# A change to a kernel

A Trainium2 kernel in Tile. Each change is traced through the code before it is run; then its result is given, and at the end why.

## The inputs

From the reference program:

~~~python
D_MODEL = 2048
BATCH = 1
SEQ = 256
DEPTH = 1
HEAD_DIM = 128
SB_HEADS = 6
SB_BLOCK = 128
DIL_GROUPS = ((128, 1), (512, 4), (2048, 16))
DIL_HEADS_PER_GROUP = 2
DIL_HEADS = DIL_HEADS_PER_GROUP * len(DIL_GROUPS)
GLA_HEADS = 4
GLA_DK = 128
GLA_DV = 256
GLA_GATE_RANK = 16
GLA_GATE_TAU = 16.0
GLA_CHUNK = 64
N_BRANCH = 3
D_FF = -(-8 * D_MODEL // (3 * 256)) * 256
N_MOD = 6
EPS = 1e-6
SB_W = SB_HEADS * HEAD_DIM
DIL_W = DIL_HEADS * HEAD_DIM
DIL_OUT_W = DIL_HEADS_PER_GROUP * HEAD_DIM
GLA_QK_W = GLA_HEADS * GLA_DK
GLA_V_W = GLA_HEADS * GLA_DV
IN_SPLITS = (SB_W, SB_W, SB_W, DIL_W, DIL_W, DIL_W, GLA_QK_W, GLA_QK_W, GLA_V_W, GLA_V_W, GLA_GATE_RANK, N_BRANCH * D_MODEL)
IN_WIDTH = sum(IN_SPLITS)
kernel_name = "hybrid_sb_dilated_gla_adaln_block"
_drawn_inputs = setup_inputs
def setup_inputs(seed: int = 0) -> dict:
    key = jax.random.key(seed)
    ks = jax.random.split(key, 20)
    L, D = DEPTH, D_MODEL
    def normal(k, shape, scale):
        return jax.random.normal(k, shape, jnp.float32) * scale
    return {
        "x": normal(ks[0], (BATCH, SEQ, D), 1.0),
        "c": normal(ks[1], (BATCH, D), 1.0),
        "w_ada": normal(ks[2], (L, D, N_MOD * D), 0.5 * D ** -0.5),
        "b_ada": normal(ks[3], (L, N_MOD * D), 0.02),
        "norm1_gain": 1.0 + normal(ks[4], (L, D), 0.02),
        "norm2_gain": 1.0 + normal(ks[5], (L, D), 0.02),
        "w_in": normal(ks[6], (L, D, IN_WIDTH), D ** -0.5),
        "sb_q_gain": 1.0 + normal(ks[7], (L, HEAD_DIM), 0.02),
        "sb_k_gain": 1.0 + normal(ks[8], (L, HEAD_DIM), 0.02),
        "dil_q_gain": 1.0 + normal(ks[9], (L, HEAD_DIM), 0.02),
        "dil_k_gain": 1.0 + normal(ks[10], (L, HEAD_DIM), 0.02),
        "w_gla_a": normal(ks[11], (L, GLA_GATE_RANK, GLA_QK_W), GLA_GATE_RANK ** -0.5),
        "b_gla_a": normal(ks[12], (L, GLA_QK_W), 0.02),
        "gla_out_gain": 1.0 + normal(ks[13], (L, GLA_DV), 0.02),
        "w_br_sb": normal(ks[14], (L, SB_W, D), SB_W ** -0.5),
        "w_br_dil": normal(ks[15], (L, DIL_OUT_W, D), DIL_OUT_W ** -0.5),
        "w_br_gla": normal(ks[16], (L, GLA_V_W, D), GLA_V_W ** -0.5),
        "w_out": normal(ks[17], (L, D, D), D ** -0.5),
        "w_ffn_in": normal(ks[18], (L, D, 2 * D_FF), D ** -0.5),
        "w_ffn_out": normal(ks[19], (L, D_FF, D), D_FF ** -0.5),
    }
def setup_inputs(seed=0):
    import zlib
    import numpy as np
    out = dict(_drawn_inputs(seed))
    spreads = {}
    factors = {'norm1_gain': 8.0,
     'norm2_gain': 8.0,
     'sb_q_gain': 28.673,
     'sb_k_gain': 30.827,
     'dil_q_gain': 8.0,
     'dil_k_gain': 8.0,
     'w_gla_a': 2.965,
     'b_gla_a': 41.957,
     'gla_out_gain': 8.0}
    for name, (base, spread) in spreads.items():
        noise = np.random.default_rng([zlib.crc32(name.encode()), seed]).standard_normal(out[name].shape)
        drawn = base * np.exp(spread * noise) if base else spread * noise
        out[name] = __import__('jax').numpy.asarray(drawn.astype(out[name].dtype))
    for name, factor in factors.items():
        out[name] = (out[name] * factor).astype(out[name].dtype)
    return out
~~~

## The kernel

This version passes the check below. Parts that the changes do not touch are left out, as marked.

~~~python
from contextlib import ExitStack, contextmanager, nullcontext
import numpy as np
import concourse.bass as bass
import concourse.tile as tile
from concourse import mybir
from concourse.masks import make_identity
from concourse._compat import with_exitstack
F32 = mybir.dt.float32
F32R = mybir.dt.float32r
U8 = mybir.dt.uint8
AF = mybir.ActivationFunctionType
ALU = mybir.AluOpType
AX = mybir.AxisListType
P = 128
T = 256
NT = T // P
D = 2048
KC = D // P
DFF = 5632
NB = 512
EPS = 1e-6
COL_A = 7680
COL_G = 7696
N_SB = 6
N_DIL = 6
N_GLA = 4
SEG_SHIFT1, SEG_SCALE1, SEG_GATE1, SEG_SHIFT2, SEG_SCALE2, SEG_GATE2 = range(6)
RATE_IN, RATE_MID, RATE_FFN = 0.8, 0.6, 0.4
DEFER = 4
AHEAD = 4000
WARM = (22, 43, 10, 3)
FIN = 13
GROUPS = ((0, 3), (3, 7), (7, 11), (11, 16))
PIECES = ((0, 3), (3, 4), (7, 4), (11, 2), (13, 3))
GLA_LEVELS = (1, 2, 4, 8, 16, 32, 64)
NFF = 11
RANK = 16
# ... lines 38 to 58 left out
def trunk(ctx: ExitStack, tc: tile.TileContext, I, out):
    nc = tc.nc
    const = ctx.enter_context(tc.tile_pool(name="const", bufs=1))
    slot = ctx.enter_context(tc.tile_pool(name="slot", bufs=1))
    wp = ctx.enter_context(tc.tile_pool(name="wp", bufs=4))
    sp = ctx.enter_context(tc.tile_pool(name="sp", bufs=3))
    psa = ctx.enter_context(tc.tile_pool(name="psa", bufs=4, space=bass.MemoryType.PSUM))
    psm = ctx.enter_context(tc.tile_pool(name="psm", bufs=4, space=bass.MemoryType.PSUM))
    far = ctx.enter_context(tc.tile_pool(name="far", bufs=1, space=bass.MemoryType.DRAM))
    uid = [0]
    def nm(base):
        uid[0] += 1
        return f"{base}_{uid[0]}"
    def S(tag, shape, dtype=F32):
        return slot.tile(shape, dtype, tag=tag, name=nm(tag))
    def small(shape, dtype=F32, bufs=8):
        return sp.tile(shape, dtype, tag="tiny", name=nm("tiny"), bufs=bufs)
    def scr(shape, dtype=F32):
        return sp.tile(shape, dtype, tag="scr", name=nm("scr"))
    def acc_bank(shape=None):
        return psa.tile(shape or [P, NB], F32, tag="acc", name=nm("acc"))
    def misc_bank(shape):
        return psm.tile(shape, F32, tag="misc", name=nm("misc"))
    @contextmanager
    def prio(offset=AHEAD):
        with tc.high_priority(offset=offset):
            start = tc.cur_priority
            yield
            n = tc.cur_priority - start
        tc.cur_priority += n
    state = {"rate": 0.0}
    bg = []
    after = []
    later = []
    def tick(n):
        state["due"] = state.get("due", 0.0) + n
        while state["due"] >= 1.0:
            state["due"] -= 1.0
            for work in (bg, after):
                if work and next(work[0], "end") == "end":
                    work.pop(0)
    def flush():
        while bg or after:
            tick(1)
    def load_weights(src, k0, k1, b, w=NB, spare=(), ahead=True):
        parts = []
        step = (2 * NB) // w
        with prio() if ahead else nullcontext():
            for ka in range(k0, k1, step):
                n = min(step, k1 - ka)
                raw = raw_tile(src, ka, b, n)
                i = len(spare) - (k1 - ka)
                if i >= 0:
                    hi = S(spare[i], [P, step, w], F32R)
                    lo = S(spare[i + 1], [P, step, w], F32R)
                else:
                    hi, lo = halves_room()
                with tc.issue_after(state["casts_after"]) if "casts_after" in state else nullcontext():
                    halve(hi[:, :n, :], lo[:, :n, :], raw[:, :n, :])
                parts += [(hi[:, i, :], lo[:, i, :]) for i in range(n)]
        return parts
    rooms = {"extra": (), "n": 0}
    def raw_tile(src, ka, b, n=2):
        i = rooms["n"] % (4 + len(rooms["extra"]))
        rooms["n"] += 1
        if i < 4:
            raw = wp.tile([P, 2, NB], F32, tag="raw", name=nm("raw"))
        else:
            raw = S(rooms["extra"][i - 4], [P, 2, NB])
        nc.sync.dma_start(raw[:, :n, :], src[b][:, ka : ka + n, :])
        return raw
    def halves_room():
        return [wp.tile([P, 2, NB], F32R, tag=tag, name=nm(tag), bufs=4) for tag in ("whi", "wlo")]
    def halve(hi, lo, raw):
        nc.scalar.copy(hi, raw)
        state["split"] = in_order(lo, raw, hi.bitcast(F32), op=ALU.subtract)
    def in_order(*args, **kw):
        with tc.issue_after(state["split"].ins) if "ordered" in state else nullcontext():
            return nc.vector.tensor_tensor(*args, **kw)
    def mm3(ps, lh, ll, rh, rl, start, stop, seeded=False):
        nc.tensor.matmul(ps, lh, rh, start=start, stop=False, skip_group_check=seeded)
        nc.tensor.matmul(ps, lh, rl, start=False, stop=False, skip_group_check=seeded)
        state["mm"] = nc.tensor.matmul(ps, ll, rh, start=False, stop=stop, skip_group_check=seeded)
    def block(pss, act, src, k0, k1, b, base=0, w=None, tiles=range(NT), go_on=False, more=False, seeded=False, steps={}):
        if w is None:
            w = load_weights(src, k0, k1, b)
        for k in range(k0, k1):
            if (k - k0) % 2 == 0 and tiles[-1] == NT - 1:
                tick(state["rate"])
            if k - k0 == DEFER and later:
                with tc.issue_after(state["mm"].ins), prio():
                    later.pop()()
            if k in steps:
                with tc.issue_after(state["mm"].ins), prio(2 * AHEAD):
                    steps[k]()
            wh, wl = w[k - k0]
            for t in tiles:
                h, l = act(base + k, t)
                mm3(pss[t], h, l, wh, wl, k == k0 and not go_on, k == k1 - 1 and not more, seeded)
    def split_from_psum(hi, lo, ps):
        nc.scalar.copy(hi, ps)
        nc.vector.tensor_tensor(lo, ps, hi.bitcast(F32), op=ALU.subtract)
    ident = const.tile([P, P], F32, name="ident")
    make_identity(nc, ident)
    made = next(i for i in reversed(nc.cur_bb.bb.instructions) if i.engine == mybir.EngineType.Pool)
    eps_c = const.tile([P, 3], F32, name="eps_c")
    nc.vector.memset(eps_c[:, 2:3], 1.0)
    ones_r = const.tile([P, P], F32R, name="ones_r")
# ... lines 167 to 170 left out
    nc.scalar.preload_act_table_set("natural_log_exp_and_others")
    first = prio(40000)
    first.__enter__()
    def by_chunk(name):
        return I[name].rearrange("o (k p) -> (o k) p", p=P)
    crow = S("H7", [P, P])
    nc.sync.dma_start(crow[0:KC, :], by_chunk("c"))
    c_ps = misc_bank([P, KC])
    c_turn = nc.tensor.transpose(c_ps, crow[:KC, :], ident[:KC, :KC])
    csil = const.tile([P, KC], F32, name="csil")
# ... lines 181 to 184 left out
    nc.vector.tensor_mul(csil, ctmp, c_ps)
    first.__exit__(None, None, None)
    rows = S("H6", [P, P])
    brow = S("H5", [P, P])
    vec = const.tile([P, 58], F32, name="vec")
    bada = const.tile([P, 96], F32, name="bada")
# ... lines 191 to 205 left out
    def turn_vectors():
        cols_ps = misc_bank([P, 64])
        nc.tensor.transpose(cols_ps[:, :58], rows[:58, :], ident[:58, :58])
        nc.scalar.copy(vec, cols_ps[:, :58])
        bada_ps = misc_bank([P, 96])
        state["row_turn"] = nc.tensor.transpose(bada_ps, brow[:96, :], ident[:96, :96])
        nc.scalar.copy(bada, bada_ps)
    def rsqrt_parts(ss, inv_n, shape):
        v = small(shape)
        nc.vector.tensor_scalar(v, ss, inv_n, EPS, op0=ALU.mult, op1=ALU.add)
        y = small(shape)
        nc.scalar.activation(y, v, AF.Ln)
        nc.scalar.activation(y, y, AF.Exp, scale=-0.5)
        z = small(shape)
        nc.vector.scalar_tensor_tensor(z, y, y, v, op0=ALU.mult, op1=ALU.mult)
        nc.vector.tensor_scalar(z, z, -0.5, 1.5, op0=ALU.mult, op1=ALU.add)
        return y, z
    def rsqrt(ss, inv_n, shape):
        v = small(shape)
        nc.vector.tensor_scalar(v, ss, inv_n, EPS, op0=ALU.mult, op1=ALU.add)
        y = small(shape)
        nc.scalar.activation(y, v, AF.Ln)
        nc.scalar.activation(y, y, AF.Exp, scale=-0.5)
        z = small(shape)
        nc.vector.tensor_mul(z, y, y)
        nc.vector.tensor_mul(z, z, v)
        nc.vector.tensor_scalar(z, z, -0.5, 1.5, op0=ALU.mult, op1=ALU.add)
        nc.vector.tensor_mul(y, y, z)
        return y
    w_ada = I["ada_rest"]
    def ada_mac(acc, raw, k):
        c = csil[:, k : k + 1]
        if k == 0:
            nc.vector.tensor_scalar(acc, raw, c, None, op0=ALU.mult)
        else:
            nc.vector.scalar_tensor_tensor(acc, raw, c, acc, op0=ALU.mult, op1=ALU.add)
    ADA_TAGS = ("T4", "T5", "OS0", "OS1", "OS2", "OD")
    mod1 = const.tile([P, 2, KC], F32, name="mod1")
    def ada_group(k0, k1, tags=ADA_TAGS, between=None):
        n = k1 - k0
        sh, sc = mod1[:, 0, k0:k1], mod1[:, 1, k0:k1]
        count = 0
        pieces = -(-n // 4)
        for i in range(pieces):
            a = k0 + n * i // pieces
            m = k0 + n * (i + 1) // pieces - a
            w = m * P
            acc = S("ada", [P, 2, w])
            for k in range(KC):
                with prio():
                    raw = S(tags[count % len(tags)], [P, 2, w])
                    nc.sync.dma_start(raw, I[f"ada_{a}_{m}"][k])
                    with tc.issue_after(state["macs_after"]) if "macs_after" in state else nullcontext():
                        ada_mac(acc, raw, k)
                count += 1
                if k < KC - 1:
                    yield
            if between is not None:
                between()
            with prio():
                c = slice(a - k0, a - k0 + m)
                sums = small([P, 2, m])
                for j in range(2):
                    turned_sums(sums[:, j, :], acc[:, j, :])
                finish_columns(sums[:, 0, :], sh[:, c], SEG_SHIFT1, a)
                finish_columns(sums[:, 1, :], sc[:, c], SEG_SCALE1, a, ROW_N1)
            yield
        gains[GROUPS.index((k0, k1))] = (sh, sc)
    def column_sum(ps, acc):
        return nc.tensor.matmul(ps, acc, ones[:, 0:1], start=True, stop=True)
    def turned_sums(dst, acc, behind=None):
        n = dst.shape[1]
        ps = misc_bank([P, n, P])
        for i in range(n):
            with tc.issue_after(behind) if behind is not None else nullcontext():
                nc.tensor.transpose(ps[:, i, :], acc[:, i * P : (i + 1) * P], ident)
        nc.vector.reduce_sum(dst, ps, axis=AX.X)
    def finish_columns(ps, dst, seg, k0, gain_row=None):
        n = dst.shape[1]
        o = seg * KC + k0
        nc.vector.tensor_tensor(dst, ps, bada[:, o : o + n], op=ALU.add)
        if gain_row is not None:
            g = vec[:, gain_row + k0 : gain_row + k0 + n]
            state["finish"] = nc.vector.scalar_tensor_tensor(dst, dst, 1.0, g, op0=ALU.add, op1=ALU.mult)
    ring = {"tags": ("AR0", "AR1"), "n": 0}
    def araw(shape, dtype=F32):
        ring["n"] += 1
        return S(ring["tags"][ring["n"] % len(ring["tags"])], shape, dtype)
    macs = []
    def mac():
        acc, j, k, raw, done = macs.pop(0)
        with tc.issue_after(state["split"].ins):
            ada_mac(acc[j], raw, k)
        if done is not None:
            after.append(done)
    def ada_segment_steps(acc, seg, done):
        for k in range(KC):
            for j in range(2):
                while len(macs) >= len(ring["tags"]):
                    mac()
                raw = araw([P, 2 * NB])
                c0 = (seg - 2) * D + j * 2 * NB
                with prio():
                    nc.sync.dma_start(raw, w_ada[k * P : (k + 1) * P, c0 : c0 + 2 * NB])
                macs.append((acc, j, k, raw, done if (k, j) == (KC - 1, 1) else None))
                yield
    def last_macs():
        while macs:
            mac()
            yield
    xT = [S(f"T{j}", [P, 4, T]) for j in range(4)]
    xin = [S(f"A{9 + j}", [P, 2, NB]) for j in range(4)]
    def load_x():
        for t in range(NT):
            for hf in range(2):
                nc.sync.dma_start(
                    xin[2 * t + hf].rearrange("p a b -> p (a b)"),
                    I["x"][t * P : (t + 1) * P, hf * 2 * NB : (hf + 1) * 2 * NB],
                )
    def norm1():
        act = nc.scalar.activation
        part = small([P, 2, NT])
        for t in range(NT):
            for hf in range(2):
                junk = S(f"H{t}", [P, 2, NB])
                act(junk, xin[2 * t + hf], AF.Square, accum_out=part[:, hf, t : t + 1])
        v, y, z, r = (small([P, NT]) for _ in range(4))
        col = lambda a, t: a[:, t : t + 1]
        for t in range(NT):
            act(col(v, t), part[:, 0, t : t + 1], AF.Identity, bias=part[:, 1, t : t + 1])
# ... lines 336 to 353 left out
    def keep_warm(n):
        ps = acc_bank()
        for _ in range(n):
            state["warm"] = nc.tensor.matmul(ps, ones_r, wide, start=True, stop=True)
    wide = S("H2", [P, NB], F32R)
    nc.vector.tensor_copy(wide, ones[:, 0:1].to_broadcast([P, NB]))
    hT = ([S(f"H{j}", [P, 4, T], F32R) for j in range(4)], [S(f"H{4 + j}", [P, 4, T], F32R) for j in range(4)])
    def make_h(k, sh, sc, early=False):
        src = xT[k // 4][:, k % 4, :]
        hf = scr([P, T])
        hi = hT[0][k // 4][:, k % 4, :]
        done = nc.scalar.activation(hi, src, AF.Identity, bias=sh, scale=sc)
        state.setdefault("h_first", done)
        state["h_hi"] = done
        if early:
            nc.vector.tensor_scalar(hf, src, sc, sh, op0=ALU.mult, op1=ALU.add)
        else:
            nc.scalar.activation(hf, src, AF.Identity, bias=sh, scale=sc)
        state["h_lo"] = nc.vector.tensor_tensor(hT[1][k // 4][:, k % 4, :], hf, hi.bitcast(F32), op=ALU.subtract)
    def h_at(k, t):
        c = slice(t * P, (t + 1) * P)
        return hT[0][k // 4][:, k % 4, c], hT[1][k // 4][:, k % 4, c]
    w_in = I["w_in"]
    A = [None] * 13
# ... lines 378 to 380 left out
    LAST = len(GROUPS) - 1
    def proj_block(g, b, w=None, carry=False):
        k0, k1 = GROUPS[g]
        go_on = bool(carried)
        pss = carried.pop() if go_on else [acc_bank() for _ in range(NT)]
        seeded = g == LAST and not go_on
# ... lines 387 to 391 left out
        block(pss, h_at, w_in, k0, k1, b, w=w, go_on=go_on, more=carry, seeded=seeded)
# ... lines 393 to 405 left out
    def h_group(g):
        k0, k1 = GROUPS[g]
        sh, sc = gains[g]
        for k in range(k0, k1):
            make_h(k, sh[:, k - k0 : k - k0 + 1], sc[:, k - k0 : k - k0 + 1], g == 0)
    early = []
    def first_group():
        k0, n = GROUPS[0]
        w = n * P
        tags = tuple(f"A{j}" for j in range(9)) + ADA_TAGS
        raws = []
        def load(ks):
            for k in ks:
                raw = S(tags[k % len(tags)], [P, 2, w])
                nc.sync.dma_start(raw, I[f"ada_{k0}_{n}"][k])
                raws.append(raw)
        load(range(0, 3))
        early.extend(load_weights(w_in, 0, 2, orders[0][0], ahead=False))
# ... lines 424 to 441 left out
        def last_mac(q):
            return ada_mac(acc[:, :, chunk(q)], raws[KC - 1][:, :, chunk(q)], KC - 1)
# ... lines 444 to 477 left out
    qg_sb = const.tile([P, 2], F32, name="qgains")
# ... lines 479 to 492 left out
        for _ in nxt:
# ... lines 494 to 510 left out
    def head(c, t):
        return A[c // 4][:, t, (c % 4) * P : (c % 4 + 1) * P]
    def head2(c):
        return A[c // 4][:, :, (c % 4) * P : (c % 4 + 1) * P]
    def heads(b):
        return A[b].rearrange("p t (h d) -> p t h d", d=P)
# ... lines 517 to 519 left out
        places, o = [], 0
        for b, h0, h1, _ in parts:
# ... lines 522 to 530 left out
        for (b, h0, h1, _), c in zip(parts, places):
# ... lines 532 to 536 left out
    def qk_turn(parts, behind=None):
        for b, h0, h1, gain in parts:
            for h in range(h0, h1, 2):
                ps = misc_bank([P, NT, 2, P])
                for t in range(NT):
                    for i in range(2):
                        with tc.issue_after(behind) if behind is not None else nullcontext():
                            nc.tensor.transpose(ps[:, t, i, :], heads(b)[:, t, h + i, :], ident)
                nc.scalar.activation(heads(b)[:, :, h : h + 2, :], ps, AF.Copy, scale=gain(h))
# ... lines 546 to 552 left out
        hi = [o[:, 0] for o in os_]
        lo = [o[:, 1] for o in os_]
        qk_turn(sb_parts, state["mm"].ins)
        both = causal.unsqueeze(1).to_broadcast([P, 2, P])
        def on_diagonal(x):
            d = x.rearrange("p (b c) -> p b c", c=P)[:, 0:3:2, :]
            nc.vector.tensor_mul(d, d, both)
# ... lines 560 to 591 left out
        raw = scr([P, KC, RANK])
# ... lines 593 to 596 left out
        ps = misc_bank([P, T])
# ... lines 598 to 644 left out
        def at(x, h, t):
            return x[:, h * T + t * P : h * T + (t + 1) * P]
        def scatter_diagonal():
            for t in range(NT):
                ps = misc_bank([P, N_GLA, P])
                for h in range(N_GLA):
                    nc.tensor.matmul(ps[:, h, :], at(kT, h, t), at(qT, h, t), start=True, stop=True)
                nc.vector.copy_predicated(
                    sc_same[:, t * N_GLA : (t + 1) * N_GLA, :],
                    lvl[:, len(GLA_LEVELS), :].unsqueeze(1).to_broadcast([P, N_GLA, P]), ps
                )
# ... lines 656 to 694 left out
        def vh(h, t):
            return A[11 + h // 2][:, t, (h % 2) * T : (h % 2 + 1) * T]
# ... lines 697 to 717 left out
    def dilated():
        qk_turn(dil_parts, state["mm"].ins)
        prob = [S(f"T{j}", [P, 2, W3]) for j in range(3)]
        mx = const.tile([P, NT, N_DIL], F32, name="dmax")
        sm = const.tile([P, NT, N_DIL], F32, name="dsum")
# ... lines 723 to 741 left out
        G = lambda x, g: x[:, :, 2 * g : 2 * g + 2]
# ... lines 743 to 752 left out
    def mixture_rows(prob, sm, lse, den, spans):
        G = lambda x, g: x[:, :, 2 * g : 2 * g + 2]
        coef = const.tile([P, NT, N_DIL], F32, name="dcoef")
        for g in range(3):
            nc.vector.tensor_mul(G(coef, g), G(sm, g), den)
        nc.vector.reciprocal(coef, coef)
        nc.vector.tensor_mul(coef, coef, lse)
        for h in range(N_DIL):
            p = prob[h // 2][:, h % 2, :]
            for t, (a, b) in enumerate(spans):
                nc.vector.tensor_scalar(p[:, a:b], p[:, a:b], coef[:, t, h : h + 1], None, op0=ALU.mult)
# ... lines 764 to 782 left out
    def columns(seg, acc):
        for _ in range(4):
            yield
        v = const.tile([P, KC], F32, name=nm("mod2"))
        for i in range(0, KC, 4):
            turned_sums(v[:, i : i + 4], acc[:, i * P : (i + 4) * P], state["mm"].ins)
            yield
        finish_columns(v, v, seg, 0, ROW_N2 if seg == SEG_SCALE2 else None)
        mod2[seg] = v
    def rows_of(name, seg, acc):
# ... lines 793 to 798 left out
        for _ in range(4):
            yield
        for q in quarters:
            ps = misc_bank([P, NB])
            for c in (slice(0, T), slice(T, NB)):
                hl = S("T6", [P, 2, T], F32R)
                hi, lo = hl[:, 0, :], hl[:, 1, :]
                nc.scalar.copy(hi, q[:, c])
                nc.vector.tensor_tensor(lo, q[:, c], hi.bitcast(F32), op=ALU.subtract)
                yield
                yield
                with tc.issue_after(state["mm"].ins):
                    nc.tensor.matmul(ps[:, c], ones_r, hi, start=True, stop=False)
                    nc.tensor.matmul(ps[:, c], ones_r, lo, start=False, stop=True)
            nc.scalar.copy(q, ps)
            yield
        state[name] = quarters
    def halves(acc):
        return [acc[:, : 2 * NB], acc[:, 2 * NB :]]
    def background():
        for seg in (SEG_SHIFT2, SEG_GATE1, SEG_SCALE2):
            if seg == SEG_GATE1:
                acc = [S(f"T{4 + j}", [P, 2 * NB]) for j in range(2)]
                yield from ada_segment_steps(acc, seg, rows_of("gate1", seg, acc))
            else:
                acc = S("ada", [P, D])
                yield from ada_segment_steps(halves(acc), seg, columns(seg, acc))
        yield from last_macs()
    bg.append(background())
    for b in range(0, 3):
# ... lines 829 to 839 left out
    state["rate"] = RATE_MID
    ring["tags"] = ("AR0", "AR1", "KC", "OD")
    rr = []
    for j in range(2):
        pss = [acc_bank() for _ in range(NT)]
        block(pss, h_at, w_in, 0, KC, 13 + j)
        r = S(f"A{j}", [P, NT, NB])
        with prio():
            for t in range(NT):
                nc.scalar.copy(r[:, t, :], pss[t])
        rr.append(r)
        if j == 0:
            groups = dilated()
    gtags = (("A2", "A3", "A4"), ("A7", "A8", "T0"))
    gates = {}
    def gate_block(n, br):
        pss = [acc_bank() for _ in range(NT)]
        block(pss, h_at, w_in, 0, KC, 15 + 4 * br + n)
        g = S(gtags[n % 2][br], [P, NT, NB])
        with prio():
            for t in range(NT):
                if n == 0:
                    nc.scalar.copy(g[:, t, :], pss[t])
                else:
                    nc.scalar.activation(g[:, t, :], pss[t], AF.Sigmoid)
        gates[n, br] = g
    gate_block(0, 0)
    mixture_rows(*groups)
    gate_block(0, 1)
    ring["tags"] = ("AR0", "AR1", "KC", "KD")
    od = mixture(groups[0])
    gate_block(0, 2)
# ... lines 872 to 874 left out
    for j in range(2):
# ... lines 876 to 878 left out
        for t in range(NT):
            o = og[t].rearrange("p h d -> p (h d)")[:, j * NB : (j + 1) * NB]
            nc.vector.tensor_mul(o, o, sg[:, t, :])
    gtag = (("A11", "A12"), ("A5", "A6"))
    for j in range(2):
        hi = S(gtag[0][j], [P, 4, T], F32R)
        lo = S(gtag[1][j], [P, 4, T], F32R)
        for t in range(NT):
            o = og[t].rearrange("p h d -> p (h d)")
            ps = misc_bank([P, 4, P])
            for i in range(4):
                c = 4 * j + i
                nc.tensor.transpose(ps[:, i, :], o[:, c * P : (c + 1) * P], ident)
            for par in range(2):
                gcol = vec[:, ROW_GG + par : ROW_GG + par + 1]
                src = ps[:, par:4:2, :]
                dh = hi[:, par:4:2, t * P : (t + 1) * P]
                dl = lo[:, par:4:2, t * P : (t + 1) * P]
                nc.scalar.activation(dh, src, AF.Copy, scale=gcol)
                nc.vector.scalar_tensor_tensor(dl, src, gcol, dh.bitcast(F32), op0=ALU.mult, op1=ALU.subtract)
        ogT[0].append(hi)
        ogT[1].append(lo)
    def sb_at(k, t):
        c = slice(t * P, (t + 1) * P)
        return sb_hi[k // 2][:, k % 2, c], sb_lo[k // 2][:, k % 2, c]
    def dil_at(k, t):
        c = slice(t * P, (t + 1) * P)
        return od[:, 0, k, c], od[:, 1, k, c]
    def gla_at(k, t):
        c = slice(t * P, (t + 1) * P)
        return ogT[0][k // 4][:, k % 4, c], ogT[1][k // 4][:, k % 4, c]
    ytags = (("A9", "A10"), ("A0", "A1"), ("T1", "T2"), ("A5", "A6"))
    yT = []
    def transpose_split(src, hi, lo, t):
        ps = misc_bank([P, 4, P])
        for i in range(4):
            nc.tensor.transpose(ps[:, i, :], src[:, i * P : (i + 1) * P], ident)
        c = slice(t * P, (t + 1) * P)
        split_from_psum(hi[:, :, c], lo[:, :, c], ps)
    def y_block(n):
        y = S("T3", [P, NT, NB])
        for br, (src, kc, act) in enumerate(
            ((I["w_br_sb"], 6, sb_at), (I["w_br_dil"], 2, dil_at), (I["w_br_gla"], 8, gla_at))
        ):
            pss = [misc_bank([P, NB]) if br == 1 else acc_bank() for _ in range(NT)]
            block(pss, act, src, 0, kc, n)
            with prio():
                for t in range(NT):
                    g = gates[n, br][:, t, :]
# ... lines 928 to 932 left out
        hi = S(ytags[n][0], [P, 4, T], F32R)
        lo = S(ytags[n][1], [P, 4, T], F32R)
        def turn():
            for t in range(NT):
                transpose_split(y[:, t, :], hi, lo, t)
# ... lines 938 to 950 left out
    def y_at(k, t):
        c = slice(t * P, (t + 1) * P)
        return yT[k // 4][0][:, k % 4, c], yT[k // 4][1][:, k % 4, c]
    while "gate1" not in state:
# ... lines 955 to 957 left out
    x2ss = const.tile([P, NT, 4], F32, name="x2ss")
    def residual(n, t, ps):
        xr = x2[n][:, t, :]
        tmp = scr([P, NB])
        nc.vector.tensor_mul(tmp, gate1[n], ps)
        nc.vector.tensor_add(xr, xr, tmp)
        junk = scr([P, NB])
        nc.scalar.activation(junk, xr, AF.Square, accum_out=x2ss[:, t, n : n + 1])
        nc.sync.dma_start(x2_far[:, n, t], xr)
    x2_far = far.tile([P, 4, NT, NB], F32, name="x2_far")
    def turn_x2(n, t):
        ps = misc_bank([P, 4, P])
        for i in range(4):
            nc.tensor.transpose(ps[:, i, :], x2[n][:, t, i * P : (i + 1) * P], ident)
        return ps
    def keep_turned(n):
        for t in range(NT):
            nc.scalar.copy(turned[n][:, :, t * P : (t + 1) * P], turn_x2(n, t))
    def norm2_steps(t):
        ss = small([P, 1])
        nc.vector.reduce_sum(ss, x2ss[:, t, :], axis=AX.X)
        r, r2 = rsqrt_parts(ss, 1.0 / D, [P, 1])
        diag = scr([P, P])
        nc.vector.tensor_scalar(diag, ident, r, r2, op0=ALU.mult, op1=ALU.mult)
        c = slice(t * P, (t + 1) * P)
        got = {}
        def turn():
            got["last"] = turn_x2(3, t)
        def norm():
            ps = misc_bank([P, P])
            nc.tensor.matmul(ps, ones, diag, start=True, stop=True)
            rows = scr([P, P])
            nc.scalar.copy(rows, ps)
            for j in range(KC // 4):
                xs, hf = scr([P, 4, P]), scr([P, 4, P])
                src = turned[j][:, :, c] if j < 3 else got["last"]
                nc.vector.tensor_tensor(xs, src, rows.unsqueeze(1).to_broadcast([P, 4, P]), op=ALU.mult)
                for i in range(4):
                    k = 4 * j + i
                    if i % 2:
                        nc.vector.tensor_scalar(
                            hf[:, i, :], xs[:, i, :], sc2[:, k : k + 1], sh2[:, k : k + 1], op0=ALU.mult, op1=ALU.add
                        )
                    else:
                        nc.scalar.activation(
                            hf[:, i, :], xs[:, i, :], AF.Identity, bias=sh2[:, k : k + 1], scale=sc2[:, k : k + 1]
                        )
                hi = h2[0][j][:, :, c]
                nc.scalar.copy(hi, hf)
                nc.vector.tensor_tensor(h2[1][j][:, :, c], hf, hi.bitcast(F32), op=ALU.subtract)
        return {4: turn, 9: norm}
    h2 = ([S(f"H{j}", [P, 4, T], F32R) for j in range(4)], [S(f"H{4 + j}", [P, 4, T], F32R) for j in range(4)])
    turned = [S(f"A{13 + n}", [P, 4, T]) for n in range(3)]
    for n in range(4):
        xr = S(("A2", "A3", "A4", "A8")[n], [P, NT, NB])
        nc.sync.dma_start(xr, I["x"][:, n * NB : (n + 1) * NB].rearrange("(t p) c -> p t c", p=P))
        x2.append(xr)
    for n in range(3):
        pss = [acc_bank() for _ in range(NT)]
        block(pss, y_at, I["w_out"], 0, KC, n)
        with prio():
            for t in range(NT):
                residual(n, t, pss[t])
        later.append(lambda n=n: keep_turned(n))
    w = load_weights(I["w_out"], 0, KC, 3, spare=("T0", "T3", "OS0", "OS1", "OS2", "OD", "A7", "A11"))
    flush()
    sh2, sc2 = mod2[SEG_SHIFT2], mod2[SEG_SCALE2]
    steps = {8: later.pop()}
    for t in range(NT):
        ps = acc_bank()
        block({t: ps}, y_at, None, 0, KC, 0, w=w, tiles=(t,), steps=steps)
        with prio(2 * AHEAD):
            residual(3, t, ps)
            steps = norm2_steps(t)
    def h2_at(k, t):
        c = slice(t * P, (t + 1) * P)
        return h2[0][k // 4][:, k % 4, c], h2[1][k // 4][:, k % 4, c]
    ftags = ["A0", "A1", "A5", "A6", "A7", "A9", "A10", "A11", "A12", "T0", "T1", "T2", "T3", "T4", "T5",
             "OS0", "OS1", "OS2", "OD", "KD", "H0", "H1"]
    w_ff = I["w_ffn_in"]
    def gate2_bg():
        acc = halves(S("ada", [P, D]))
        yield from ada_segment_steps(acc, SEG_GATE2, rows_of("gate2", SEG_GATE2, acc))
        yield from last_macs()
    state["rate"] = RATE_FFN
    ring["tags"] = ("AR0", "AR1", "KC")
    act = []
    act_sums = []
    LATE = {8: ("KC", "AR0"), 9: ("AR1", "A15")}
    def left_sums(tags, scratch, xh, xl):
        hi, lo = (S(tag, [P, 4, 2, P], F32R) for tag in tags)
        full, raw = S(scratch[0], [P, 4, T]), S(scratch[1], [P, 4, 2, P])
        nc.vector.tensor_tensor(full, xh.bitcast(F32), xl.bitcast(F32), op=ALU.add)
        (a0, a1), (b0, b1) = ([full[:, c : c + 2, t * P : (t + 1) * P] for t in range(NT)] for c in (0, 2))
        nc.vector.tensor_tensor(raw[:, 0], a1, b1, op=ALU.add)
        nc.vector.tensor_tensor(raw[:, 1], raw[:, 0], a0, op=ALU.subtract)
        nc.vector.tensor_tensor(raw[:, 2], a0, a1, op=ALU.subtract)
        nc.vector.tensor_tensor(raw[:, 3], b0, raw[:, 1], op=ALU.subtract)
        nc.scalar.copy(hi, raw)
        nc.vector.tensor_tensor(lo, raw, hi.bitcast(F32), op=ALU.subtract)
        return hi, lo
    def paired(act, sums, places, src, b0, b1, p0, p1, k1):
        (c11, c21), (c12, c22) = p0, p1
        n = len(sums)
        side, held = misc_bank([P, NB]), scr([P, NB])
        def halved(raw):
            hi, lo = halves_room()
            halve(hi, lo, raw)
            return hi, lo
        def differ(x, y, tag=None, into=None):
            d = S(tag, [P, 2, NB]) if into is None else into
            state["split"] = in_order(d, x, y, op=ALU.subtract)
            return d
        with prio():
            raws = {(c, b, g): raw_tile(src, 4 * g + c, b) for c, b in ((0, b0), (0, b1), (2, b1), (2, b0)) for g in range(n)}
            raws = [[raws[c, b, g] for c in (0, 2) for b in (b0, b1)] for g in range(n)]
            t1 = [differ(r[1], r[0], p[0]) for p, r in zip(places, raws)]
            t2 = [differ(r[3], t, p[1]) for p, r, t in zip(places, raws, t1)]
            first = [halved(r[0]) for r in raws] + [halved(t) for t in t1]
            t3 = [differ(r[3], r[1], p[0]) for p, r in zip(places, raws)]
            first += [halved(t) for t in t2] + [halved(r[2]) for r in raws] + [halved(t) for t in t3]
        rest = []
        for q in range(2 * n):
            g, k = q % n, 4 * n + 2 * q
            if q < n:
                with prio():
                    differ(raws[g][2], t2[g], into=t2[g])
            w = load_weights(src, k, k + 2, b0)
            with prio():
                rest.append((w, halved(raws[g][3] if q < n else t2[g])))
        def add(dst):
            with prio(2 * AHEAD):
                nc.vector.tensor_tensor(dst, c21, held, op=ALU.add)
        def times(ps, left, right, g, start=False):
            hi, lo = right
            for i in range(2):
                h, l = left(g, i)
                mm3(ps, h, l, hi[:, i, :], lo[:, i, :], start and i == 0, i == 1, seeded=True)
        def product(ps, left, start=False):
            for g in range(n):
                times(ps, left, first.pop(0), g, start and g == 0)
        total = lambda q: lambda g, i: (sums[g][0][:, q, i, :], sums[g][1][:, q, i, :])
        part = lambda c, t: lambda g, i: act(4 * g + c + i, t)
        product(c11, part(0, 0), True)
        with prio(2 * AHEAD):
            nc.scalar.copy(c21, c11)
        product(side, total(0), True)
        with prio(2 * AHEAD):
            nc.scalar.copy(held, side)
        product(c21, total(1))
        add(c12)
        product(c11, part(2, 0))
        product(c21, total(2))
        add(c22)
        for q, (w, right) in enumerate(rest):
            k = 4 * n + 2 * q
            block(p0, act, None, k, k + 2, 0, w=w, go_on=True, more=True, seeded=True)
            if q < n:
                times(c12, total(3), right, q)
            else:
                times(c21, part(2, 1), right, q - n)
        block(p0, act, src, 8 * n, k1, b0, go_on=True, seeded=True)
    for i in range(NFF):
        pg = [acc_bank() for _ in range(NT)]
        if i == 0:
            w = load_weights(w_ff, 0, KC, 0, spare=("A12", "KD", "A9", "A10", "A0", "A1", "T1", "T2"))
            for t in range(NT):
                block(pg, h2_at, None, 0, KC, 0, w=w, tiles=(t,), steps=steps if t == 0 else {})
            bg.append(gate2_bg())
            pu = [acc_bank() for _ in range(NT)]
        else:
            pu = [acc_bank() for _ in range(NT)]
            state["rate"] = (2 if i < 7 else 4) * RATE_FFN
            paired(h2_at, h2_sums, [("A13", "A14")], w_ff, i, NFF + i, pg, pu, KC)
            state["rate"] = 0.0
            if i in LATE:
                assert not macs
                with prio():
                    act_sums.append(left_sums(LATE[i], ("A13", "A14"), *act[i - min(LATE)]))
        sgs = []
        with prio():
            for t in range(NT):
                sg = scr([P, NB])
                nc.scalar.activation(sg, pg[t], AF.Silu)
                sgs.append(sg)
        if i == 0:
            block(pu, h2_at, w_ff, 0, KC, NFF)
            h2_sums = [left_sums(("A2", "A3"), ("A13", "A14"), h2[0][0], h2[1][0])]
            rooms["extra"] = ("A4", "A8")
            state["ordered"] = True
        else:
            block(pu, h2_at, w_ff, 4, KC, NFF + i, go_on=True, seeded=True)
        hi = S(ftags[2 * i], [P, 4, T], F32R)
        lo = S(ftags[2 * i + 1], [P, 4, T], F32R)
        with prio():
            for t in range(NT):
                nc.vector.tensor_mul(sgs[t], sgs[t], pu[t])
        def turn(sgs=sgs, hi=hi, lo=lo):
            for t in range(NT):
                transpose_split(sgs[t], hi, lo, t)
        later.append(turn)
        act.append((hi, lo))
    x2 = []
    for n in range(4):
        xr = S(f"H{4 + n}", [P, NT, NB])
        nc.sync.dma_start(xr, x2_far[:, n])
        x2.append(xr)
    def act_at(k, t):
        c = slice(t * P, (t + 1) * P)
        return act[k // 4][0][:, k % 4, c], act[k // 4][1][:, k % 4, c]
    LASTK, LASTC = 4, NB // 2
    def add_out(n, t, ps, a=0, end=NB, base=0, store=True):
        tmp = scr([P, end - a])
        nc.vector.tensor_mul(tmp, gate2[n][:, a:end], ps[:, a - base : end - base])
        xr = x2[n][:, t, a:end]
        nc.vector.tensor_add(xr, xr, tmp)
        if store:
            nc.sync.dma_start(out[t * P : (t + 1) * P, n * NB + a : n * NB + end], xr)
    KF = 4 * NFF
    CUT = KF - 14
    w_fo = I["w_ffn_out"]
    K0 = 4 * len(act_sums)
    for n in range(4):
        if n % 2 == 0:
            rooms["extra"] = ("A4", "A8", "H2", "H3")[: 2 + n]
            both = [[acc_bank() for _ in range(NT)] for _ in range(2)]
            paired(act_at, act_sums, [("A13", "A14"), ("A2", "A3")], w_fo, n, n + 1, *both, KF)
        pss = both[n % 2]
        if n == 3:
            rooms["extra"] = ()
            block(pss, act_at, w_fo, K0, CUT, n, more=True, go_on=True, seeded=True)
            w = load_weights(w_fo, CUT, KF, n, spare=("H2", "H3", "H4", "H5", "A2", "A3"))
            block(pss, act_at, None, CUT, KF, 0, w=w, tiles=(0,), go_on=True, seeded=True)
            with prio():
                add_out(n, 0, pss[0])
            block(pss, act_at, None, CUT, KF - LASTK, 0, w=w, tiles=(1,), go_on=True, more=True, seeded=True)
            side = acc_bank()
            for cols, ps in ((slice(0, NB - LASTC), pss[1][:, : NB - LASTC]), (slice(NB - LASTC, NB), side[:, :LASTC])):
                for k in range(KF - LASTK, KF):
                    wh, wl = w[k - CUT]
                    h, l = act_at(k, 1)
                    mm3(ps, h, l, wh[:, cols], wl[:, cols], k == KF - LASTK and cols.start > 0, k == KF - 1, seeded=True)
                if cols.start == 0:
                    add_out(n, 1, pss[1], end=NB - LASTC)
                    add_out(n, 1, pss[1], NB - LASTC, store=False)
            add_out(n, 1, side, NB - LASTC, base=NB - LASTC)
        else:
            if n == 1:
                block(pss, act_at, w_fo, K0, KF, n, go_on=True, seeded=True)
            if n == 0:
                flush()
                gate2 = state["gate2"]
                with prio():
                    for t in range(NT):
                        add_out(n, t, pss[t])
                continue
            kept = S("H4", [P, NT, NB])
            with prio():
                for t in range(NT):
                    nc.scalar.copy(kept[:, t, :], pss[t])
            for t in range(NT):
                add_out(n, t, kept[:, t, :])
_INS = ["x", "c", "b_ada", "norm1_gain", "norm2_gain", "sb_q_gain", "sb_k_gain", "dil_q_gain", "dil_k_gain", "w_gla_a",
        "b_gla_a", "gla_out_gain"]
def in_blocks(w, starts):
    k = w.shape[0] // P
    return np.stack([w[:, c : c + NB].reshape(k, P, NB).transpose(1, 0, 2) for c in starts])
def laid_out(w):
    blocks = lambda a: range(0, a.shape[1], NB)
    gates = [COL_G + NB * i for i in range(12)]
    out = {"w_in": in_blocks(w["w_in"], [NB * i for i in range(15)] + gates)}
    out["in_a"] = w["w_in"][:, COL_A : COL_A + RANK].reshape(KC, P, RANK).transpose(1, 0, 2)
    for name in ("w_br_sb", "w_br_dil", "w_br_gla", "w_out", "w_ffn_in", "w_ffn_out"):
        out[name] = in_blocks(w[name], blocks(w[name]))
    ada = w["w_ada"][:, : 2 * D].reshape(KC, P, 2, KC, P)
    for a, m in PIECES:
        out[f"ada_{a}_{m}"] = ada[:, :, :, a : a + m].reshape(KC, P, 2, m * P)
    out["ada_rest"] = w["w_ada"][:, 2 * D :]
    return {name: np.ascontiguousarray(a) for name, a in out.items()}
def kernel(**inputs):
    import concourse.bacc as _bacc
    from concourse.bass_utils import run_bass_kernel_spmd as _run
    nc = _bacc.Bacc("TRN2", target_bir_lowering=False, num_devices=1, dynamic_dma_scratch_size=4096)
    arrays, aps = {}, {}
    for name in _INS:
# ... lines 1243 to 1248 left out
    for name, a in arrays.items():
        aps[name] = nc.dram_tensor(name, a.shape, mybir.dt.from_np(a.dtype), kind="ExternalInput").ap()
    out = nc.dram_tensor("out", (T, D), F32, kind="ExternalOutput").ap()
# ... lines 1252 to 1256 left out
~~~

## The check

Each version is built for the chip and then run in the instruction-level simulator with its race detector on. The run must end, and the outputs must be finite and agree with the reference within bounds. A version can fail by a data race, a semaphore race, a deadlock, NaN or inf, wrong values, a read of memory that it has not written, or a refusal by the build. The simulator fills memory that was never written with NaN and refuses most reads of bytes that still belong to an earlier tile. Tile gives a tile its slot at its first write; tiles of one tag take their slots in the order in which the code first writes them, while other ready work may be reordered; a deadlock over slots is found when the kernel is built.

## Change 1, to the kernel above

~~~diff
--- before.py
+++ after.py
@@ -100,7 +100,7 @@
     def flush():
         while bg or after:
             tick(1)
-    def load_weights(src, k0, k1, b, w=NB, spare=(), ahead=True):
+    def load_weights(src, k0, k1, b, w=NB, spare=(), ahead=True, front=()):
         parts = []
         step = (2 * NB) // w
         with prio() if ahead else nullcontext():
@@ -108,7 +108,9 @@
                 n = min(step, k1 - ka)
                 raw = raw_tile(src, ka, b, n)
                 i = len(spare) - (k1 - ka)
-                if i >= 0:
+                if ka - k0 < len(front):
+                    hi, lo = (S(tag, [P, step, w], F32R) for tag in front[ka - k0 : ka - k0 + 2])
+                elif i >= 0:
                     hi = S(spare[i], [P, step, w], F32R)
                     lo = S(spare[i + 1], [P, step, w], F32R)
                 else:
@@ -1021,13 +1023,15 @@
         later.append(lambda n=n: keep_turned(n))
     w = load_weights(I["w_out"], 0, KC, 3, spare=("T0", "T3", "OS0", "OS1", "OS2", "OD", "A7", "A11"))
     flush()
+    rooms["extra"] = ("KC",)
     sh2, sc2 = mod2[SEG_SHIFT2], mod2[SEG_SCALE2]
     steps = {8: later.pop()}
     for t in range(NT):
         ps = acc_bank()
         block({t: ps}, y_at, None, 0, KC, 0, w=w, tiles=(t,), steps=steps)
+        with prio(3 * AHEAD):
+            residual(3, t, ps)
         with prio(2 * AHEAD):
-            residual(3, t, ps)
             steps = norm2_steps(t)
     def h2_at(k, t):
         c = slice(t * P, (t + 1) * P)
@@ -1042,7 +1046,13 @@
     state["rate"] = RATE_FFN
     ring["tags"] = ("AR0", "AR1", "KC")
     act = []
+    def act_at(k, t):
+        c = slice(t * P, (t + 1) * P)
+        return act[k // 4][0][:, k % 4, c], act[k // 4][1][:, k % 4, c]
     act_sums = []
+    KF = 4 * NFF
+    w_fo = I["w_ffn_out"]
+    PLACES = [("A13", "A14"), ("A2", "A3")]
     LATE = {8: ("KC", "AR0"), 9: ("AR1", "A15")}
     def left_sums(tags, scratch, xh, xl):
         hi, lo = (S(tag, [P, 4, 2, P], F32R) for tag in tags)
@@ -1056,10 +1066,9 @@
         nc.scalar.copy(hi, raw)
         nc.vector.tensor_tensor(lo, raw, hi.bitcast(F32), op=ALU.subtract)
         return hi, lo
-    def paired(act, sums, places, src, b0, b1, p0, p1, k1):
-        (c11, c21), (c12, c22) = p0, p1
-        n = len(sums)
-        side, held = misc_bank([P, NB]), scr([P, NB])
+    def paired(act, sums, places, src, b0, b1, k1):
+        n = len(places)
+        p0 = c11, c21 = [acc_bank() for _ in range(NT)]
         def halved(raw):
             hi, lo = halves_room()
             halve(hi, lo, raw)
@@ -1071,9 +1080,27 @@
         with prio():
             raws = {(c, b, g): raw_tile(src, 4 * g + c, b) for c, b in ((0, b0), (0, b1), (2, b1), (2, b0)) for g in range(n)}
             raws = [[raws[c, b, g] for c in (0, 2) for b in (b0, b1)] for g in range(n)]
+            first = [halved(r[0]) for r in raws]
+        def times(ps, left, right, g, start=False):
+            hi, lo = right
+            for i in range(2):
+                h, l = left(g, i)
+                mm3(ps, h, l, hi[:, i, :], lo[:, i, :], start and i == 0, i == 1, seeded=True)
+        def product(ps, left, start=False):
+            for g in range(n):
+                times(ps, left, first.pop(0), g, start and g == 0)
+        total = lambda q: lambda g, i: (sums[g][0][:, q, i, :], sums[g][1][:, q, i, :])
+        part = lambda c, t: lambda g, i: act(4 * g + c + i, t)
+        product(c11, part(0, 0), True)
+        with prio(2 * AHEAD):
+            nc.scalar.copy(c21, c11)
+        yield
+        p1 = c12, c22 = [acc_bank() for _ in range(NT)]
+        side, held = misc_bank([P, NB]), scr([P, NB])
+        with prio():
             t1 = [differ(r[1], r[0], p[0]) for p, r in zip(places, raws)]
             t2 = [differ(r[3], t, p[1]) for p, r, t in zip(places, raws, t1)]
-            first = [halved(r[0]) for r in raws] + [halved(t) for t in t1]
+            first += [halved(t) for t in t1]
             t3 = [differ(r[3], r[1], p[0]) for p, r in zip(places, raws)]
             first += [halved(t) for t in t2] + [halved(r[2]) for r in raws] + [halved(t) for t in t3]
         rest = []
@@ -1088,19 +1115,6 @@
         def add(dst):
             with prio(2 * AHEAD):
                 nc.vector.tensor_tensor(dst, c21, held, op=ALU.add)
-        def times(ps, left, right, g, start=False):
-            hi, lo = right
-            for i in range(2):
-                h, l = left(g, i)
-                mm3(ps, h, l, hi[:, i, :], lo[:, i, :], start and i == 0, i == 1, seeded=True)
-        def product(ps, left, start=False):
-            for g in range(n):
-                times(ps, left, first.pop(0), g, start and g == 0)
-        total = lambda q: lambda g, i: (sums[g][0][:, q, i, :], sums[g][1][:, q, i, :])
-        part = lambda c, t: lambda g, i: act(4 * g + c + i, t)
-        product(c11, part(0, 0), True)
-        with prio(2 * AHEAD):
-            nc.scalar.copy(c21, c11)
         product(side, total(0), True)
         with prio(2 * AHEAD):
             nc.scalar.copy(held, side)
@@ -1117,18 +1131,22 @@
             else:
                 times(c21, part(2, 1), right, q - n)
         block(p0, act, src, 8 * n, k1, b0, go_on=True, seeded=True)
+        yield p0, p1
+    def start_next(*args):
+        work = paired(*args)
+        next(work)
+        return work
     for i in range(NFF):
-        pg = [acc_bank() for _ in range(NT)]
         if i == 0:
-            w = load_weights(w_ff, 0, KC, 0, spare=("A12", "KD", "A9", "A10", "A0", "A1", "T1", "T2"))
+            pg = [acc_bank() for _ in range(NT)]
+            w = load_weights(w_ff, 0, KC, 0, front=("A12", "KD", "AR0", "AR1"), spare=("A9", "A10", "A0", "A1"))
             for t in range(NT):
                 block(pg, h2_at, None, 0, KC, 0, w=w, tiles=(t,), steps=steps if t == 0 else {})
             bg.append(gate2_bg())
             pu = [acc_bank() for _ in range(NT)]
         else:
-            pu = [acc_bank() for _ in range(NT)]
             state["rate"] = (2 if i < 7 else 4) * RATE_FFN
-            paired(h2_at, h2_sums, [("A13", "A14")], w_ff, i, NFF + i, pg, pu, KC)
+            pg, pu = next(work)
             state["rate"] = 0.0
             if i in LATE:
                 assert not macs
@@ -1141,12 +1159,17 @@
                 nc.scalar.activation(sg, pg[t], AF.Silu)
                 sgs.append(sg)
         if i == 0:
-            block(pu, h2_at, w_ff, 0, KC, NFF)
+            block(pu, h2_at, w_ff, 0, KC - 2, NFF, more=True)
             h2_sums = [left_sums(("A2", "A3"), ("A13", "A14"), h2[0][0], h2[1][0])]
             rooms["extra"] = ("A4", "A8")
             state["ordered"] = True
         else:
-            block(pu, h2_at, w_ff, 4, KC, NFF + i, go_on=True, seeded=True)
+            block(pu, h2_at, w_ff, 4, KC - 2, NFF + i, go_on=True, more=True, seeded=True)
+        if i < NFF - 1:
+            work = start_next(h2_at, h2_sums, [("A13", "A14")], w_ff, i + 1, NFF + i + 1, KC)
+        else:
+            work = start_next(act_at, act_sums, PLACES, w_fo, 0, 1, KF)
+        block(pu, h2_at, w_ff, KC - 2, KC, NFF + i, go_on=True, seeded=True)
         hi = S(ftags[2 * i], [P, 4, T], F32R)
         lo = S(ftags[2 * i + 1], [P, 4, T], F32R)
         with prio():
@@ -1162,9 +1185,6 @@
         xr = S(f"H{4 + n}", [P, NT, NB])
         nc.sync.dma_start(xr, x2_far[:, n])
         x2.append(xr)
-    def act_at(k, t):
-        c = slice(t * P, (t + 1) * P)
-        return act[k // 4][0][:, k % 4, c], act[k // 4][1][:, k % 4, c]
     LASTK, LASTC = 4, NB // 2
     def add_out(n, t, ps, a=0, end=NB, base=0, store=True):
         tmp = scr([P, end - a])
@@ -1173,15 +1193,11 @@
         nc.vector.tensor_add(xr, xr, tmp)
         if store:
             nc.sync.dma_start(out[t * P : (t + 1) * P, n * NB + a : n * NB + end], xr)
-    KF = 4 * NFF
     CUT = KF - 14
-    w_fo = I["w_ffn_out"]
     K0 = 4 * len(act_sums)
     for n in range(4):
         if n % 2 == 0:
-            rooms["extra"] = ("A4", "A8", "H2", "H3")[: 2 + n]
-            both = [[acc_bank() for _ in range(NT)] for _ in range(2)]
-            paired(act_at, act_sums, [("A13", "A14"), ("A2", "A3")], w_fo, n, n + 1, *both, KF)
+            both = next(work)
         pss = both[n % 2]
         if n == 3:
             rooms["extra"] = ()
@@ -1203,7 +1219,10 @@
             add_out(n, 1, side, NB - LASTC, base=NB - LASTC)
         else:
             if n == 1:
-                block(pss, act_at, w_fo, K0, KF, n, go_on=True, seeded=True)
+                block(pss, act_at, w_fo, K0, KF - 2, n, go_on=True, more=True, seeded=True)
+                rooms["extra"] = ("A4", "A8", "H2", "H3")
+                work = start_next(act_at, act_sums, PLACES, w_fo, 2, 3, KF)
+                block(pss, act_at, w_fo, KF - 2, KF, n, go_on=True, seeded=True)
             if n == 0:
                 flush()
                 gate2 = state["gate2"]
~~~

### Trace

**Step 1. The hunks in order.**
- `load_weights` gains `front`: the first pairs go to named one-slot tags.
- After `flush()`, `rooms["extra"] = ("KC",)`. `residual(3, ...)` moves to priority offset 3*AHEAD.
- `act_at`, `KF`, `w_fo` and `PLACES` are defined earlier.
- `paired` becomes a generator. Its first part loads all raws, halves `r[0]`, runs `product(c11, part(0, 0), True)` and the copy to `c21`, then yields. `p1`, `side`, `held` and every difference come after the yield.
- `start_next` runs the first part. The i = 0 weights use `front=("A12","KD","AR0","AR1")` and four spares.
- The `pu` block stops at KC-2, `start_next` is called, then `block(pu, ..., KC - 2, KC, ...)` loads the last weight piece. At i = 10 the started work is `w_fo` with two places.
- In the output loop, n = 1 is split the same way around a start for columns 2 and 3, with extras of four tags.

**Step 2. `front` by hand.** With w = NB, step = 2, and ka = 0, 2, ..., 14. ka = 0 takes A12/KD and ka = 2 takes AR0/AR1. ka = 4..10 give i = -8..-2, so four `whi`/`wlo` pairs, matching bufs=4. ka = 12 takes A9/A10 and ka = 14 takes A0/A1. AR0 and AR1 are `[P, 2*NB]`, the same 4 KiB. Their earlier readers are `mac()` calls, all emitted by `flush()`. The later `gate2_bg` users are appended after the `pg` blocks, so they follow the readers of these weights. This holds.

**Step 3. KC as a raw room.** With one extra, each fifth raw goes to KC. The `pu` loads for k = 0..14 are traced before the ticks of that block make any `araw` tile in KC, and each KC raw is read only by its own `halve`. The extras change to A4/A8 before `start_next`, so KC is free for `LATE[8]`. No collision.

**Step 4. PSUM slots.** `psa` has four slots. At `start_next`, `pu` holds two and `pg` was last read by the two Silu activations already traced, so `c11`/`c21` take the `pg` slots. `c12`/`c22` are first written by `add`, after `tensor_mul(sgs[t], sgs[t], pu[t])` has released `pu`. Does `c21`, seeded by ScalarE, get added to? The Trainium skill (PSUM page) says that engine writes leave `has_written` alone and any matmul write sets it. The previous occupants were written over all 512 columns, so the later `product(c21, ...)` accumulates. This closes.

**Step 5. Ticks and names.** At i = 0, the blocks 0..14 and 14..16 give 7 + 1 = 8 ticks, as one block of 16 did. The first part of `paired` has no `block`, so no tick moves. `next(work)` first returns at the bare `yield`, then gives `(p0, p1)`. `len(places)` is 1 for FFN-in and 2 for FFN-out, as the sums have. `LATE` sums at i = 8 and 9 exist before the start at i = 10.

**Step 6. Raw rooms for FFN-in, n = 1.** The first part makes 4 raws: r0, r1, r3, r2. Then `block(pu, ..., KC-2, KC)` makes a fifth. Rooms are 4 `raw` slots plus A4 and A8, so six consecutive rooms are distinct. The fifth has its own room even while r0..r3 wait for the second part. Then `load_weights` for q = 0 takes the sixth. The seventh, at q = 1, needs the room of r0, released by `t1`, which is earlier on the vector chain. So i = 1..10 have no stall here.

**Step 7. Raw rooms for FFN-out at i = 10, n = 2.** Extras are still ("A4", "A8"), so six rooms. The comprehension makes 4 x 2 = 8 raws: 1, 2 = r0 (g 0, 1); 3, 4 = r1; 5, 6 = r3; 7, 8 = r2. Then `first = [halved(r[0]) for r in raws]` halves raws 1 and 2. After the yield of the first part, `block(pu, h2_at, w_ff, KC - 2, KC, NFF + i, ...)` has `w=None`, so it calls `raw_tile` for raw 9 and `halve` on it.

Which readers release raws 1..6? Raws 1 and 2 are also read by `t1 = differ(r[1], r[0], p[0])`. Raws 3 and 4 are read by `t1` and `t3`; 5 and 6 by `t2`, `t3` and a `halved` in `rest`. All of these are traced after `next(work)`, hence after raw 9's `halve`. A tile is released only when all its accessors are done.

Can raw 9 get a room? Raws 1..6 are six consecutive counts, so they fill all four `raw` slots, A4 and A8, whatever the starting count. If raw 9 falls on A4 or A8, that room is raw 3's. If it falls on tag `raw`, all four slots are held by tiles among 1..6, and any wp tile among raws 7 and 8 is first written ahead of it. So raw 9 waits for at least one of the difference instructions.

**Step 8. May `t1` run ahead of raw 9?** By data alone it may: it reads raws 1 and 3 and writes A13. But `differ` uses `state["split"] = in_order(...)`, and `in_order` wraps in `tc.issue_after(state["split"].ins)` once `"ordered" in state`, set at i = 0. `halve` also sets `state["split"]`. The vector chain is: split of raw 1, split of raw 2, split of raw 9, then `t1`. So `t1` must be issued after raw 9's split, which needs raw 9's DMA, which needs a room that only `t1` or a later difference releases. That is a cycle, independent of priorities: raw 9 DMA → split 9 → `t1` → release → raw 9 DMA.

Did the earlier arrangement have it? There the whole `pu` block was traced before the raws, and `t1` followed the raws directly with no split of a ninth raw between them. Raws 7 and 8 then waited only on `t1`, which waited on neither. The old count of eight raws over six rooms is thus consistent.

**Step 9. The second start.** At n = 1 the extras give 8 rooms, and the 8 raws fill them. `block(pss, act_at, w_fo, KF - 2, KF, n, ...)` then asks for a ninth room, again ahead of `t1` on the ordered vector chain. The same cycle recurs there.

**Step 10. Remaining places.** `scr` (3 slots) holds two `sgs` plus `held`, as the turn of the previous pass is popped in the later `block(p0, ..., 8 * n, k1, ...)`, after `held` is first written. The A13/A14 order keeps left sums before the next differences. The `residual` priority alters no slot order. The left-out lines do not touch this chain.

**Step 11. Weighing.** One certain fault stands: the slot cycle of raw 9 at i = 10, repeated at n = 1. It depends on no schedule choice, since the slot order and the vector edges are fixed. It should surface when the kernel is built, before any value is computed. The forecast is a deadlock over slots.

Verdict before the run: it deadlocks (chance of passing: 4 in 100).

### Result

The version deadlocked.

~~~text
DeadlockException: Deadlock detected!
Tile H3_2638_12457 (needed by I-12458, InstDMACopy from kernel.py::130) is waiting for a slot of tag 'H3' of pool 'slot' (bufs=1); all of that tag's slots are held by H3_1487_6955.
Tile H7_2485_11646 (needed by I-11647, InstDMACopy from kernel.py::1186) is waiting for a slot of tag 'H7' of pool 'slot' (bufs=1); all of that tag's slots are held by H7_1491_6959.
Tile raw_2471_11593 (needed by I-11594, InstDMACopy from kernel.py::130) is waiting for a slot of tag 'raw' of pool 'wp' (bufs=4); all of that tag's slots are held by raw_2465_11581, raw_2466_11583, raw_2467_11585, raw_2468_11587.
Tile A4_2517_11708 (needed by I-11709, InstDMACopy from kernel.py::130) is waiting for a slot of tag 'A4' of pool 'slot' (bufs=1); all of that tag's slots are held by A4_2469_11589.
Tile A8_2522_11718 (needed by I-11719, InstDMACopy from kernel.py::130) is waiting for a slot of tag 'A8' of pool 'slot' (bufs=1); all of that tag's slots are held by A8_2470_11591.
Tile H2_2698_12728 (needed by I-12729, InstDMACopy from kernel.py::130) is waiting for a slot of tag 'H2' of pool 'slot' (bufs=1); all of that tag's slots are held by H2_2637_12455.
If the tiles on a line above must be live at the same time, raise bufs= for their tag or give some of them another tag.
  line 1271, in kernel: with tile.TileContext(nc) as tc:
~~~

## Trying a fix

Steps 7 to 9 found this cycle. raw_2465 to raw_2468, A4_2469 and A8_2470 are the six held rooms, and raw_2471 is the seventh request. The last weight piece must be loaded and split before each start's raws, so that no split precedes `t1` without a room.

~~~diff
--- before.py
+++ after.py
@@ -1166,9 +1166,10 @@
         else:
             block(pu, h2_at, w_ff, 4, KC - 2, NFF + i, go_on=True, more=True, seeded=True)
+        w = load_weights(w_ff, KC - 2, KC, NFF + i)
         if i < NFF - 1:
             work = start_next(h2_at, h2_sums, [("A13", "A14")], w_ff, i + 1, NFF + i + 1, KC)
         else:
             work = start_next(act_at, act_sums, PLACES, w_fo, 0, 1, KF)
-        block(pu, h2_at, w_ff, KC - 2, KC, NFF + i, go_on=True, seeded=True)
+        block(pu, h2_at, None, KC - 2, KC, 0, w=w, go_on=True, seeded=True)
         hi = S(ftags[2 * i], [P, 4, T], F32R)
         lo = S(ftags[2 * i + 1], [P, 4, T], F32R)
@@ -1222,6 +1223,7 @@
                 block(pss, act_at, w_fo, K0, KF - 2, n, go_on=True, more=True, seeded=True)
                 rooms["extra"] = ("A4", "A8", "H2", "H3")
+                w = load_weights(w_fo, KF - 2, KF, n)
                 work = start_next(act_at, act_sums, PLACES, w_fo, 2, 3, KF)
-                block(pss, act_at, w_fo, KF - 2, KF, n, go_on=True, seeded=True)
+                block(pss, act_at, None, KF - 2, KF, 0, w=w, go_on=True, seeded=True)
             if n == 0:
                 flush()
~~~

The weight piece's raw is freed by its own split, so raw 6 reuses that room at i = 10, and raws 7 and 8 wait only on the two `t1` differences. At n = 1 nine raws cover eight rooms and the last reuses the piece's room. The piece and two halved raws hold three of four `whi`/`wlo` pairs until their matmuls, which need nothing later. What remains is a fault that the deadlock hid in PSUM seeding or in the `scr` slots; none is visible. Chance of passing: 82 in 100.

The patched version stopped with an error in the simulator.

~~~text
RuntimeError: Attempt to read from psum tensor acc_1687_7927 but that data is in the middle of an accumulation group. 
~~~

### A second try, on top of the first

The run shows the slot deadlock gone; a fault that it hid now shows. The message says that acc_1687_7927 is read while its accumulation group is open. By the order in which tiles are named, it is likely a `pu` bank of i = 0. There `block(pu, h2_at, w_ff, 0, KC - 2, NFF, more=True)` opens the group with `seeded=False`, so the check follows it, and leaves it open. The last block carries `stop`, but change 1 gave it `seeded=True` for every i, hence `skip_group_check`, and a skipped matmul evidently does not close the group. `tensor_mul(sgs[t], sgs[t], pu[t])` then reads it. A repair must close the group in the mode that opened it: unseeded at i = 0, as in the version that passes. Passes i >= 1 and n = 1 are seeded throughout.

~~~diff
--- before.py
+++ after.py
@@ -1171,5 +1171,5 @@
         else:
             work = start_next(act_at, act_sums, PLACES, w_fo, 0, 1, KF)
-        block(pu, h2_at, None, KC - 2, KC, 0, w=w, go_on=True, seeded=True)
+        block(pu, h2_at, None, KC - 2, KC, 0, w=w, go_on=True, seeded=i > 0)
         hi = S(ftags[2 * i], [P, 4, T], F32R)
         lo = S(ftags[2 * i + 1], [P, 4, T], F32R)
~~~

At i = 0 the matmuls into each `pu` bank again carry the same flags as the one block of 16 did, and only `product(c11, ...)` into another bank stands between them, so the check sees the group opened and closed. Later passes keep the seeded mode that their ScalarE and VectorE seeds need. The slot order is unchanged, so the build should end. A wrong identification of acc_1687, or a later value or slot fault in the FFN-out starts, is the remaining risk. Chance of passing: 86 in 100.

The patched version passed the check.

The last run confirms, in the simulator alone and not on a chip, that the deadlock and the open group are gone. The first patch cures the slot cycle; the second changes only `skip_group_check`, so it only satisfies the simulator's group check: the matmuls, their operands and their start and stop flags are the same with and without it, and the open group was no fault in the sums that a chip would compute. "none is visible" was false: the `seeded` mix stood in printed lines. Raws 7 and 8 also wait on `halved(r[0])`. Starts below i = 10 fit six rooms, so reordering them was not needed; the n = 1 hunk was not tested alone.

## Why change 1 failed

By the stated Tile rule, tiles of one tag are first written in code order, and `in_order` adds issue order on the vector engine. A load whose split is chained ahead of `t1` may therefore need no room that `t1` or a later difference frees. Before the change the whole `pu` block came ahead of the raws, and no foreign split stood between.

The second fault has its own rule, borne out by the runs: the simulator's check wants a group opened with tracked matmuls to be closed by a tracked one before it is read. Before the change, the one call for `pu` at i = 0 used one `seeded` value for all of k.

On a chip. The build stops while the instructions are being ordered, so no program exists and nothing reaches a chip.

The trace in hindsight. Steps 7 and 8 decided the deadlock. One detail of step 8 is false: in the earlier kernel raws 7 and 8 did not wait only on `t1`, since r0 was also read by `halved(r[0])`, traced after `t1` and `t2`. Those splits need neither raw 7 nor raw 8, so the step's conclusion stands. The message settles the open room phase: raw_2465 took a `raw` slot first, so the ninth raw is also on `raw` and needs a third release. The names agree: the four H tiles end at H7_2485 if the ninth raw is number 2477.

Step 9's second cycle was never run alone. The patched version does not have it, because `w` is loaded before `start_next`.

Step 11 counts one certain fault, yet a second was there. Step 5 compares the split `pu` block at i = 0 with the single block by its ticks and not by `seeded`. Step 10's words "The left-out lines do not touch this chain" rested on unprinted lines.

To carry over. When a change puts other traced work between a group of loads and the instructions that release their slots, check whether that work needs a slot of the same rooms and also joins an explicit issue order ahead of the releasing instructions. Count the loads against the rooms for the largest n, not just the usual one. When an accumulation is cut into two calls, compare every argument of both parts with the one call that they replace.
